# A change to a kernel

A Trainium2 kernel in raw Bass. Each change is traced through the code before it is run; then its result is given, and at the end why.

## The inputs

From the reference program:

~~~python
D_MODEL = 1024
BATCH = 1
SEQ = 256
DEPTH = 1
DEC_BATCH = 1
DEC_SEQ = 64
PAST_LEN = 256
CHUNK = 64
Q_BLOCK = 128
A_HEADS = 8
A_DH = 64
A_DV = 2 * A_DH
B_HEADS = 16
B_DH = 64
ROPE_THETA = 500000.0
ROPE_DIMS = A_DH // 4
N_GROUPS = 4
EXP_PER_GROUP = 8
N_EXPERTS = N_GROUPS * EXP_PER_GROUP
TOP_K = 2
D_EXPERT = 256
EPS = 1e-6
NEG_INF = -1e30
A_QW = 2 * A_HEADS * A_DH
A_KW = 2 * A_HEADS * A_DH
A_VW = A_HEADS * A_DV
B_W = B_HEADS * B_DH
IN_COLS = A_QW + A_KW + A_VW + 3 * B_W + 2 * D_MODEL
kernel_name = 'hybrid_diffattn_stickbreak_hmoe_stream_step'
_drawn_inputs = setup_inputs
def setup_inputs(seed: int = 0) -> dict:
    key = jax.random.key(seed)
    ks = jax.random.split(key, 32)
    f32 = jnp.float32
    def nrm(k, shape, scale):
        return jax.random.normal(k, shape, dtype=f32) * scale
    D = D_MODEL
    return {
        'x_prompt': nrm(ks[0], (BATCH, SEQ, D), 1.0),
        'x_sample': nrm(ks[1], (DEC_BATCH, DEC_SEQ, D), 1.0),
        'cache_a_k': nrm(ks[2], (DEPTH, DEC_BATCH, PAST_LEN, 2 * A_HEADS, A_DH), 1.0),
        'cache_a_v': nrm(ks[3], (DEPTH, DEC_BATCH, PAST_LEN, A_HEADS, A_DV), 1.0),
        'cache_b_k': nrm(ks[4], (DEPTH, DEC_BATCH, PAST_LEN, B_HEADS, B_DH), 1.0),
        'cache_b_v': nrm(ks[5], (DEPTH, DEC_BATCH, PAST_LEN, B_HEADS, B_DH), 1.0),
        'c_prompt': nrm(ks[6], (BATCH, D), 1.0),
        'c_sample': nrm(ks[7], (DEC_BATCH, D), 1.0),
        'norm1_g': 1.0 + nrm(ks[8], (DEPTH, D), 0.02),
        'norm2_g': 1.0 + nrm(ks[9], (DEPTH, D), 0.02),
        'w_ada': nrm(ks[10], (DEPTH, D, 6 * D), 0.5 * D ** -0.5),
        'b_ada': nrm(ks[11], (DEPTH, 6 * D), 0.02),
        'w_in': nrm(ks[12], (DEPTH, D, IN_COLS), D ** -0.5),
        'a_qnorm_g': 1.0 + nrm(ks[13], (DEPTH, A_DH), 0.02),
        'a_knorm_g': 1.0 + nrm(ks[14], (DEPTH, A_DH), 0.02),
        'a_lam_q1': nrm(ks[15], (DEPTH, A_DH), 0.1),
        'a_lam_k1': nrm(ks[16], (DEPTH, A_DH), 0.1),
        'a_lam_q2': nrm(ks[17], (DEPTH, A_DH), 0.1),
        'a_lam_k2': nrm(ks[18], (DEPTH, A_DH), 0.1),
        'a_subln_g': 1.0 + nrm(ks[19], (DEPTH, A_DV), 0.02),
        'w_oa': nrm(ks[20], (DEPTH, A_VW, D), A_VW ** -0.5),
        'w_ob': nrm(ks[21], (DEPTH, B_W, D), B_W ** -0.5),
        'w_out': nrm(ks[22], (DEPTH, D, D), D ** -0.5),
        'w_rg': nrm(ks[23], (DEPTH, D, N_GROUPS), D ** -0.5),
        'b_rg': nrm(ks[24], (DEPTH, N_GROUPS), 0.01),
        'w_re': nrm(ks[25], (DEPTH, D, N_EXPERTS), D ** -0.5),
        'b_re': nrm(ks[26], (DEPTH, N_EXPERTS), 0.01),
        'w1': nrm(ks[27], (DEPTH, N_EXPERTS, D, D_EXPERT), D ** -0.5),
        'w3': nrm(ks[28], (DEPTH, N_EXPERTS, D, D_EXPERT), D ** -0.5),
        'w2': nrm(ks[29], (DEPTH, N_EXPERTS, D_EXPERT, D), D_EXPERT ** -0.5),
    }
def setup_inputs(seed=0):
    import zlib
    import numpy as np
    out = dict(_drawn_inputs(seed))
    spreads = {}
    factors = {'cache_b_k': 7.11,
     'cache_b_v': 3.284,
     'norm1_g': 3.039,
     'norm2_g': 6.121,
     'a_qnorm_g': 8.0,
     'a_knorm_g': 2.926,
     'a_lam_q1': 7.977,
     'a_lam_k1': 8.0,
     'a_lam_q2': 8.0,
     'a_lam_k2': 8.0,
     'a_subln_g': 8.0,
     'b_rg': 8.0,
     'b_re': 8.0,
     'cache_a_k': 8.0,
     'cache_a_v': 8.0}
    for name, (base, spread) in spreads.items():
        noise = np.random.default_rng([zlib.crc32(name.encode()), seed]).standard_normal(out[name].shape)
        drawn = base * np.exp(spread * noise) if base else spread * noise
        out[name] = __import__('jax').numpy.asarray(drawn.astype(out[name].dtype))
    for name, factor in factors.items():
        out[name] = (out[name] * factor).astype(out[name].dtype)
    return out
~~~

## The kernel

This version passes the check below. Parts that the changes do not touch are left out, as marked.

~~~python
from contextlib import ExitStack
import numpy as np
import concourse.bass as bass
from concourse import mybir
P = 128
D = 1024
KD = D // P
SEQ, DEC, PAST = 256, 64, 256
TOK = SEQ + DEC
TILES = 3
PADDED = TILES * P
A_HEADS, B_PAIRS = 8, 8
GROUPS, PER_GROUP = 4, 8
EXPERTS = GROUPS * PER_GROUP
PAIRS = EXPERTS // 2
RING = 3
FE = 256
# ... lines 18 to 23 stand in the diff
ADA_COLS = 256
UNIT = 3 * P
MIX_COLS = 256
ALU = mybir.AluOpType
ACT = mybir.ActivationFunctionType
AX = mybir.AxisListType.X
# ... lines 30 to 33 left out
C_ID, C_TRI, C_LT, C_ROPEC, C_ROPES = 0, 128, 256, 384, 432
C_TOK, C_THR, C_W4, C_W8, C_E = 480, 483, 488, 492, 500
C_ALL = 532
def shape_constants():
# ... lines 38 to 48 left out
    c[:, C_ROPES:C_ROPES + 48] = np.concatenate([-sin, sin], 2).reshape(P, 48)
    c[:, C_TOK:C_TOK + 3] = pos
    c[:, C_THR:C_THR + MAX_ROUNDS] = np.arange(MAX_ROUNDS) * SLOTS
    c[:, C_W4:C_W4 + 4] = 4 - np.arange(4)
# ... lines 53 to 59 stand in the diff
    return P if t < 2 else DEC
def build(nc, t_in, t_out):
    g = t_in
    ctx = ExitStack()
    with ctx:
        def sem(name):
            return ctx.enter_context(nc.semaphore(name))
        top = nc.sbuf_base
        end = top + nc.sbuf_bytes_remaining
        def place(name, shape, dt, at):
            assert at + 4 * int(np.prod(shape[1:])) <= end, name
            return nc.alloc_sbuf_tensor_at(name, shape, dt, offset=at)
        cursor = [(top + 31) // 32 * 32]
        def take(name, shape, dt=F32):
            at = cursor[0]
            cursor[0] += (4 * int(np.prod(shape[1:])) + 31) // 32 * 32
            return place(name, shape, dt, at)
        cst = take("cst", [P, C_ALL])
        ident = cst[:, C_ID:C_ID + P]
        tri_neg = cst[:, C_TRI:C_TRI + P]
        before = cst[:, C_LT:C_LT + P]
# ... lines 81 to 84 left out
        lam_rows = take("lam_rows", [P, 4, 64])
        lam_prod = take("lam_prod", [P, 2, 64])
        lam_sum = take("lam_sum", [P, 2])
        lam_exp = take("lam_exp", [P, 2])
        neg_lam = take("neg_lam", [P, 1])
        gqk = take("gqk", [P, 4, 64])
        vec_rows = take("vec_rows", [80, P])
        vec_cols = take("vec_cols", [P, 80])
        c_cols = take("c_cols", [P, KD, 32])
        lam_end = cursor[0]
        subln = take("subln", [P, 1])
        c_sig = take("c_sig", [80, P])
        mod = take("mod", [P, 48, 2])
        gain1 = take("gain1", [P, KD, 2])
# ... lines 99 to 105 left out
        x_sb = take("x_sb", [P, TILES, D])
        xnT = take("xnT", [P, KD, PADDED])
        hT_hi = take("hT_hi", [P, KD, PADDED], F32R)
        hT_lo = take("hT_lo", [P, KD, PADDED], F32R)
        oT_hi = take("oT_hi", [P, KD, TOK], F32R)
        oT_lo = take("oT_lo", [P, KD, TOK], F32R)
        hT_at = cursor[0] - 4 * (2 * KD * PADDED + 2 * KD * TOK)
        raw_at = cursor[0]
# ... lines 114 to 117 left out
        attn_at = cursor[0]
        stage = [take(f"stage{j}", [P, TILES, UNIT]) for j in range(2)]
# ... lines 120 to 136 left out
        osq = take("osq", [P, TILES, P])
        o_ss = take("o_ss", [P, 3])
        o_ln = take("o_ln", [P, 3])
# ... lines 140 to 153 stand in the diff
        b_vT = take("b_vT", [P, PADDED])
        b_v = [take(f"b_v{j}", [P, TILES, P]) for j in range(2)]
        b_ktok = [take(f"b_ktok{j}", [P, TILES, P]) for j in range(2)]
# ... lines 157 to 162 left out
        sig = [place(f"sig{m}", [P, TOK], F32, attn_at + 4 * TOK * m) for m in range(2)]
        sig_r = [place(f"sig_r{m}", [P, TOK], F32, attn_at + 4 * TOK * (2 + m)) for m in range(2)]
        late = attn_at + 16 * TOK
        g1b = place("g1b", [P, 2, D], F32, late)
        wtmp = place("wtmp", [P, TILES, MIX_COLS], F32, late + 8192)
        ew = []
        cursor[0] = ew_at = (end - RING * 2 * 4 * (2 * KD * FE + 2 * D)) // 32 * 32
        for q in range(2 * RING):
            ew.append((take(f"e{q}_w1", [P, KD, FE]), take(f"e{q}_w3", [P, KD, FE]), take(f"e{q}_w2", [P, 2, D])))
        ya, yb = (place(n, [P, TILES, D], F32, ew_at + 2 * 4 * (2 * KD * FE + 2 * D) * (j + 1)) for j, n in enumerate(("ya", "yb")))
        cursor[0] = hT_at
# ... lines 174 to 224 left out
        assert cursor[0] <= y_at + 8 * D
        ps = ctx.enter_context(nc.psum_tensor("ps", [P, 8, 512], F32))
        h2_dram = nc.dram_tensor("h2_rows", [PADDED, D], F32).ap()
        tab_dram = nc.dram_tensor("slot_table", [MAX_ROUNDS * SLOTS * EXPERTS, 3], F32).ap()
        y_dram = nc.dram_tensor("expert_rows", [1 + 2 * TOK, D], F32).ap()
        small_in = sem("small_in"); rows_in = sem("rows_in"); x_in = sem("x_in"); router_in = sem("router_in")
# ... lines 231 to 233 left out
        ada_in = [sem(f"ada_in{n}") for n in range(4)]; late_in = [sem(f"late_in{n}") for n in range(2)]
        ada_used = sem("ada_used"); late_used = sem("late_used")
        first_out = sem("first_out"); late_out = sem("late_out"); mod_T = sem("mod_T"); mod_ready = sem("mod_ready")
# ... lines 237 to 243 stand in the diff
        a_sq = sem("a_sq"); a_ss = sem("a_ss"); a_rs = sem("a_rs"); a_scaled = sem("a_scaled"); a_roped = sem("a_roped")
        a_stored = [sem(f"a_stored{j}") for j in range(2)]
        a_qkT = sem("a_qkT"); a_qkT_act = sem("a_qkT_act"); a_qkT_dve = sem("a_qkT_dve")
# ... lines 247 to 280 left out
        w_ada3 = g["w_ada"].rearrange("(k p) n -> p k n", p=P)
        prj3 = [g[n].rearrange("(k p) n -> p k n", p=P) for n in ("w_oa", "w_ob", "w_out")]
        def f32(ap):
            return ap.bitcast(F32)
        def ring_count(r, p):
            return r * len(range(p % RING, PAIRS, RING)) + p // RING + 1
# ... lines 287 to 330 stand in the diff
                sp.dma_start(kc[:], ks.rearrange("(t p) n -> p t n", p=P)[:, :, bass.ds(h * P, P)]).then_inc(s, 16)
                sp.dma_start(vc[:], vs.rearrange("(t p) n -> p t n", p=P)[:, :, bass.ds(h * P, P)]).then_inc(s, 16)
            def store(src_k, src_v, outs, h, s):
                kp, vp, kss, vss = outs
                for dst, src in ((kp, src_k), (vp, src_v)):
                    sp.dma_start(dst.rearrange("(t p) n -> p t n", p=P)[:, :, bass.ds(h * P, P)], src[:, 0:2, :]).then_inc(s, 16)
                for dst, src in ((kss, src_k), (vss, src_v)):
                    sp.dma_start(dst[:, bass.ds(h * P, P)], src[0:DEC, 2, :]).then_inc(s, 16)
            def a_cache_load(h, j, first):
                if not first:
# ... lines 341 to 343 left out
            def a_weights(h, j):
                sp.wait_ge(split_done, S_A + h + 1)
                load_unit(0, h + 2, j)
            def a_store(h, j):
                sp.wait_ge(a_roped, h + 1)
# ... lines 349 to 354 stand in the diff
            a_weights(1, 1)
            a_store(0, 0)
            for n in range(2):
# ... lines 358 to 365 left out
            for j in range(2):
                sp.wait_ge(split_done, S_A + 7 + j)
                load_prj(j, prj3[0] if j else w_in3[:, :, 6 * D:7 * D], 0)
# ... lines 369 to 375 left out
            def mix_loads(gate_col, prj, s0, c):
                for j in range(2):
                    units = sp.to_reg(s0 + 2 * c - 1 + j)
                    sp.wait_ge(small_in, 16)
# ... lines 380 to 422 left out
            def load_pair(r, p):
                q, after = p % RING, sp.to_reg(PAIRS * r + max(p, 2))
                sp.wait_ge(small_in, 16)
# ... lines 426 to 430 left out
                sp.wait_ge(small_in, 16)
# ... lines 432 to 439 left out
            count = sp.alloc_register("sp_rounds")
# ... lines 441 to 446 left out
            for t in range(2):
                sp.wait_ge(y_done, t + 1)
                sp.dma_start(t_out["y_prompt"][t * P:(t + 1) * P], x_sb[:, t, :]).then_inc(stored, 16)
            sp.wait_ge(y_sample_done, 1)
            sp.dma_start(t_out["y_sample"], x_sb[0:DEC, 2, :]).then_inc(stored, 16)
# ... lines 452 to 455 left out
        def _(pe):
            def bank(b):
                return ps[:, b, :]
            def mm3(out, lhs_hi, lhs_lo, rhs_hi, rhs_lo, first, last):
                nc.tensor.matmul(out, lhs_hi, rhs_hi, start=first, stop=False, skip_group_check=True)
                nc.tensor.matmul(out, lhs_hi, rhs_lo, start=False, stop=False, skip_group_check=True)
                return nc.tensor.matmul(out, lhs_lo, rhs_hi, start=False, stop=last, skip_group_check=True)
            def mm(out, lhs, rhs, first, last=True):
                return nc.tensor.matmul(out, lhs, rhs, start=first, stop=last, skip_group_check=True)
# ... lines 465 to 467 left out
            nc.tensor.transpose(ps[:, 0, 0:80], vec_rows[:], ident[0:80, 0:80]).then_inc(vecT_done, 1)
            pe.wait_ge(vec_ready, 1)
            def ada(buf, out, done):
                n = ADA_COLS // len(out)
                for k in range(KD):
                    for m in range(len(out)):
                        last = mm(out[m], c_cols[:, k, :], buf[:, k, m * n:(m + 1) * n], k == 0, k == KD - 1)
                last.then_inc(done, 1)
            def rows_to_columns(src, k, b):
# ... lines 477 to 503 stand in the diff
                ada(ada_late[n], [ps[32 * b:32 * b + 32, 7, 384:512] for b in (2 * n, 2 * n + 1)], late_used)
            def mix_part(c, s0, j, first):
                rhs_hi, rhs_lo, done, used = ((hT_hi, hT_lo, x_g, x_e), (oT_hi, oT_lo, x_o, x_mix))[j]
                pe.wait_ge(split_done, s0 + 2 * c + j + 1)
                if not first:
                    pe.wait_ge(used, (0 if s0 == S_MIXA else 8) + 2 * c)
                for m in range(2):
                    sl = slice(m * P, (m + 1) * P)
                    for k in range(KD):
                        last = mm3(ps[:, 2 * j + m, 0:TOK], w_hi[j][:, k, sl], w_lo[j][:, k, sl],
                                   rhs_hi[:, k, 0:TOK], rhs_lo[:, k, 0:TOK], k == 0, k == KD - 1)
                last.then_inc(done, 1)
            def gate(c, s0, first):
                mix_part(c, s0, 0, first)
            def mix(c, s0, first):
                if not first:
                    gate(c, s0, False)
                mix_part(c, s0, 1, first)
            def proj_tile(h, j, t, first):
                if t == 0:
                    pe.wait_ge(split_done, S_A + h + 1)
                if not first:
# ... lines 526 to 533 stand in the diff
            def a_iteration(h, j, P_on, qk_on, s1_on, o_on, cache_value):
                jq = 1 - j
                if P_on:
                    proj_tile(h, j, 0, isinstance(h, int) and h == 0)
                if o_on:
# ... lines 539 to 546 left out
                    for t, pairs in ((0, ((0, v[:, 0, :]),)), (1, ((1, v[:, 0, :]), (2, v[:, 1, :]))),
                                     (2, ((3, vc[:, 0, :]), (4, vc[:, 1, :]), (5, v[:, 2, :])))):
                        for n, (blk, rhs) in enumerate(pairs):
                            last = mm(ps[:, 7, t * P:(t + 1) * P], aT[:, blk * P:(blk + 1) * P], rhs,
# ... lines 551 to 739 left out
            for u in range(4):
                pe.wait_ge(split_done, S_OUT + u + 1)
                for t in range(TILES):
# ... lines 743 to 747 left out
                    for k in range(KD):
                        sl = slice(t * P, min((t + 1) * P, TOK))
# ... lines 750 to 826 left out
            def down(r, p):
# ... lines 828 to 834 left out
                for part in range(2):
                    for m in range(2):
                        for half in range(2):
                            c = slice(SLOTS * half, SLOTS * (half + 1))
                            last = mm(ps[c, 5 + part, :], hidT[j][:, m, c], ew[2 * q + half][2][:, m, part * 512:(part + 1) * 512],
# ... lines 840 to 850 left out
                        down(r, p - 1)
                    hid_T(r, p)
                down(r, PAIRS - 1)
# ... lines 854 to 859 stand in the diff
            def root(dst, tmp, src, n, done):
                A(tmp, src, ACT.Ln, bias=eps[:, 0:1], scale=1.0 / n)
                act.drain()
                A(dst, tmp, ACT.Exp, scale=-0.5).then_inc(done, 1)
            def norm_rows(scratch, added=None):
                for t in range(TILES):
                    if added is not None:
                        act.wait_ge(o_added, added + t)
                    A(scratch[:, t, :], x_sb[:, t, :], ACT.Square, accum_out=stat[:, t:t + 1])
                act.drain()
                root(rstd[:], stat_ln[:], stat[:], D, n_rstd)
            def norm_out():
# ... lines 872 to 903 stand in the diff
                    act.wait_ge(a_staged, 3 * h)
                    if not (isinstance(h, int) and h == 1):
                        act.wait_ge(a_ss, h - 1)
# ... lines 907 to 911 left out
                if loaded is not None:
                    split(jq, loaded, None if isinstance(h, int) and h == 0 else (a_proj, 3 * h),
                          MIX_COLS if isinstance(h, int) and h >= 7 else UNIT)
                def stage_out(t):
# ... lines 916 to 921 left out
                    A(stage[j][:, t, :], ps[:, t, 0:UNIT], ACT.Copy).then_inc(a_staged, 1)
                if P_on:
                    stage_out(0)
                if o_on:
                    act.wait_ge(a_pv, h - 2)
                    A(osq[:], ps[:, 7, 0:PADDED].rearrange("p (t c) -> p t c", t=TILES), ACT.Square).then_inc(a_osq, 1)
# ... lines 928 to 937 left out
                if o_on:
                    act.wait_ge(a_oT, h - 2)
                    A(oT_hi[:, bass.ds(h - 3, 1), :].rearrange("p a n -> p (a n)"), ps[:, 4, 0:TOK], ACT.Copy,
                      scale=subln[:, 0:1]).then_inc(a_ohi, 1)
                if qk_on:
                    act.wait_ge(a_qkT, h)
                    A(qkT[:, 0:512], ps[:, 3, :], ACT.Copy).then_inc(a_qkT_act, 1)
                if o_on:
                    act.wait_ge(late_used, 2 * h - 4)
                    A(late_rows[:, bass.ds((h - 3) * P, P)], ps[:, 7, 384:512], ACT.Copy).then_inc(late_out, 1)
                if P_on:
                    stage_out(2)
                if s1_on:
                    act.wait_ge(a_aT, h - 1)
                    A(aT[:, 0:512], ps[:, 3, :], ACT.Copy).then_inc(a_aT_act, 1)
# ... lines 953 to 966 left out
            def mix(c, s0, n0, next_loaded, first):
                for m in range(2):
# ... lines 969 to 971 left out
                    A(sig[m][:], ps[:, m, 0:TOK], ACT.Exp, scale=-1.0).then_inc(x_e, 1)
# ... lines 973 to 981 left out
            def b_iteration(p, j, P_on, z_on, w_on, loaded):
# ... lines 983 to 988 left out
                if P_on:
                    act.wait_ge(b_q, p + 1)
                    A(b_qT[j][:], ps[:, 0, 0:TOK], ACT.Copy, scale=0.125).then_inc(b_q_out, 1)
                if w_on:
                    act.wait_ge(b_o, p - 1)
                    A(oT_hi[:, bass.ds(p - 2, 1), :].rearrange("p a n -> p (a n)"), ps[:, 3, 0:TOK], ACT.Copy).then_inc(b_ohi, 1)
# ... lines 995 to 1010 left out
                if P_on:
# ... lines 1012 to 1014 left out
                    A(b_kT[j][:, 0:TOK], ps[:, 1, 0:TOK], ACT.Copy).then_inc(b_k_out, 1)
# ... lines 1016 to 1028 left out
            for s in range(2):
                act.wait_ge(gb_done, s + 1)
                A(g1b[:, s, :], ps[:, 4 + 2 * s:6 + 2 * s, :], ACT.Copy).then_inc(gb_ready, 1)
            act.wait_ge(x_mix, 16)
            A(oT_hi[:], xnT[:, :, 0:TOK], ACT.Copy).then_inc(m_hi, 1)
            for s in range(2):
                act.wait_ge(gb_done, s + 3)
                A(g2b[:, s, :], ps[:, 4 + 2 * s:6 + 2 * s, :], ACT.Copy).then_inc(gb_ready, 1)
# ... lines 1037 to 1041 left out
            for k in range(0, KD, 2):
                act.wait_ge(n_T, KD + k + 1)
                for s, sl in PADDED_SEQUENCES:
                    last = A(xnT[:, k, sl], ps[:, k, sl], ACT.Identity, scale=gain2[:, k, s:s + 1],
                             bias=mod[:, 24 + k, s:s + 1])
# ... lines 1047 to 1049 left out
            for t in range(TILES):
                for half in range(2):
                    act.wait_ge(r_T, 2 * t + half + 1)
                    A(h2tok[:, t, half * 512:(half + 1) * 512], ps[:, 2 + 2 * t + half, :], ACT.Copy).then_inc(r_rows, 1)
# ... lines 1054 to 1059 left out
            def columns_out(r, p):
                act.wait_ge(e_Ta, PAIRS * r + p + 1)
                act.wait_ge(e_h, PAIRS * r + p + 1)
                A(xgT[p % 2][:, 0:4, :], ps[:, 0, :].rearrange("p (k s) -> p k s", k=4), ACT.Copy).then_inc(e_xTa, 1)
            def expo(r, p):
                act.wait_ge(e_h, PAIRS * r + p + 3)
                act.wait_ge(e_hid, PAIRS * r + p + 1)
                A(h_e[p % 2][:], ps[:, 2 + p % 2, 0:FE], ACT.Exp, scale=-1.0).then_inc(e_exp, 1)
            def hid_out(r, p):
                act.wait_ge(e_hT, PAIRS * r + p + 3)
                act.wait_ge(e_y, PAIRS * r + p + 1)
                A(hidT[p % 2][:], ps[:, 4, 0:2 * P].rearrange("p (m s) -> p m s", m=2), ACT.Copy).then_inc(e_hTc, 1)
            def rows_out(r, p):
                act.wait_ge(e_y, PAIRS * r + p + 3)
                act.wait_ge(y_stored[p % 2], 16 * (8 * r + p // 2 + 1))
                A(y_sb[p % 2][:, 0:512], ps[:, 5, :], ACT.Copy, scale=row_w[:, p:p + 1]).then_inc(e_ya, 1)
# ... lines 1076 to 1087 left out
        def _(dve):
            V = nc.vector
            dve.wait_ge(c_act, 1)
            V.tensor_scalar(c_sig[64:80, :], c_sig[64:80, :], 1.0, None, ALU.add)
# ... lines 1092 to 1094 left out
            V.tensor_tensor(vec_rows[64:80, :], vec_rows[64:80, :], c_sig[64:80, :], ALU.mult).then_inc(c_dve, 1)
            dve.wait_ge(vecT_done, 1)
            V.tensor_copy(vec_cols[:], ps[:, 0, 0:80])
            V.memset(c_cols[:], 0.0)
# ... lines 1099 to 1111 stand in the diff
                    V.tensor_scalar(dst[:, t, :], x_sb[:, t, :], rstd[:, t:t + 1], None, ALU.mult).then_inc(n_scaled, 1)
            def norm_out():
                for k in range(1, KD, 2):
                    dve.wait_ge(n_T, k + 1)
                    V.tensor_copy(xnT[:, k, :], ps[:, 0 if k == KD - 1 else k, 0:PADDED]).then_inc(n_out_v, 1)
            def modulate(dst, src, k, gain, shift, sequences=SEQUENCES):
                for s, sl in sequences:
                    last = V.tensor_scalar(dst[:, k, sl], src[:, sl], gain[:, k, s:s + 1],
                                           mod[:, shift + k, s:s + 1], ALU.mult, ALU.add)
                return last
            def mod_columns(lo, parts, gain, scale_at, norm_at):
                for src in parts:
                    n = int(np.prod(src.shape[1:-1]))
# ... lines 1125 to 1131 stand in the diff
                V.scalar_tensor_tensor(gain[:], mod[:, scale_at:scale_at + KD, :], 1.0,
                                       vec_cols[:, norm_at:norm_at + KD].unsqueeze(2).broadcast_to([P, KD, 2]),
# ... lines 1134 to 1160 stand in the diff
                V.tensor_scalar(a_rec[:, 1, parts[0][0]:parts[-1][0] + 1], a_rec[:, 1, parts[0][0]:parts[-1][0] + 1],
                                neg_lam[:, 0:1], None, ALU.mult)
                for t, sl in parts:
                    V.tensor_scalar(amap[:, sl], probs[0][:, sl], a_rec[:, 0, t:t + 1], None, ALU.mult)
                dve.drain()
                for t, sl in parts:
                    last = V.scalar_tensor_tensor(amap[:, sl], probs[1][:, sl], a_rec[:, 1, t:t + 1], amap[:, sl],
                                                  ALU.mult, ALU.add)
                last.then_inc(a_comb, 1)
            def a_iteration(h, j, qk_on, s1_on, o_on, split_on):
                jq = 1 - j
                if qk_on:
                    dve.wait_ge(a_sq, h)
                    V.tensor_reduce(ss[:].rearrange("p (t n) -> p t n", t=TILES),
                                    sq[:].rearrange("p t (n c) -> p t n c", n=4), AX, ALU.add).then_inc(a_ss, 1)
                    dve.wait_ge(a_rs, h)
                    st = stage[jq][:, :, 0:256].rearrange("p t (n c) -> p t n c", n=4)
                    V.tensor_tensor(st, st, rs[:].rearrange("p (t n) -> p t n", t=TILES).unsqueeze(3).broadcast_to([P, TILES, 4, 64]),
                                    ALU.mult).then_inc(a_scaled, 1)
                if o_on:
                    dve.wait_ge(a_osq, h - 2)
                    V.tensor_reduce(o_ss[:], osq[:], AX, ALU.add).then_inc(a_oss, 1)
# ... lines 1183 to 1185 left out
                    V.tensor_tensor(o_n[:], ps[:, 7, 0:PADDED].rearrange("p (t c) -> p t c", t=TILES),
                                    o_rs[:].unsqueeze(2).broadcast_to([P, TILES, P]), ALU.mult).then_inc(a_on, 1)
                if s1_on:
# ... lines 1189 to 1191 left out
                    V.tensor_scalar(a_nmx[:, :, 2:3], a_mx[:, :, 2:3], -1.0, None, ALU.mult).then_inc(a_max[1], 1)
                    dve.wait_ge(a_exp[1], h - 1)
                    combine([(2, slice(384, 704))], 1)
                if o_on:
                    dve.wait_ge(a_ohi, h - 2)
                    dst = lambda x: x[:, bass.ds(h - 3, 1), :].rearrange("p a n -> p (a n)")
                    V.scalar_tensor_tensor(dst(oT_lo), ps[:, 4, 0:TOK], subln[:, 0:1], f32(dst(oT_hi)),
                                           ALU.mult, ALU.subtract).then_inc(a_olo, 1)
# ... lines 1200 to 1207 left out
                if qk_on:
# ... lines 1209 to 1214 left out
                    V.tensor_scalar(a_nmx[:, :, 0:2], a_mx[:, :, 0:2], -1.0, None, ALU.mult).then_inc(a_max[0], 1)
# ... lines 1216 to 1225 left out
            def mix(c, s0, n0, split_next):
# ... lines 1227 to 1236 left out
                for m in range(2):
                    dst = xnT[:, bass.ds(2 * c + m, 1), 0:TOK].rearrange("p a n -> p (a n)")
                    if n0:
                        V.tensor_tensor(sig_r[m][:], sig_r[m][:], ps[:, 2 + m, 0:TOK], ALU.mult)
                        dve.drain()
                        V.tensor_tensor(dst, dst, sig_r[m][:], ALU.add).then_inc(x_mix, 1)
                    else:
                        V.tensor_tensor(dst, sig_r[m][:], ps[:, 2 + m, 0:TOK], ALU.mult).then_inc(x_mix, 1)
# ... lines 1245 to 1253 left out
            def b_iteration(p, j, P_on, z_on, w_on, split_on, stored):
                jz = 1 - j
                if w_on:
                    dve.wait_ge(b_ohi, p - 1)
                    dst = lambda x: x[:, bass.ds(p - 2, 1), :].rearrange("p a n -> p (a n)")
                    V.tensor_tensor(dst(oT_lo), ps[:, 3, 0:TOK], f32(dst(oT_hi)), ALU.subtract).then_inc(b_olo, 1)
                if split_on:
                    split(S_B + p + 1, jz, MIX_COLS if isinstance(p, int) and p >= 7 else UNIT)
                if z_on:
# ... lines 1263 to 1266 left out
                    V.scalar_tensor_tensor(z_sp[1][:], ps[:, 6:8, 0:192], 0.0, z_na[1][:], ALU.max, ALU.add).then_inc(b_sp, 1)
# ... lines 1268 to 1270 left out
                    V.tensor_copy(b_ktok[jz][:], ps[:, 2, 0:PADDED].rearrange("p (t c) -> p t c", t=TILES)).then_inc(b_tk_out, 1)
# ... lines 1272 to 1274 left out
                    V.tensor_copy(b_v[jz][:], ps[:, 3, 0:PADDED].rearrange("p (t c) -> p t c", t=TILES)).then_inc(b_v_out, 1)
# ... lines 1276 to 1293 left out
            V.tensor_tensor(oT_lo[:], xnT[:, :, 0:TOK], f32(oT_hi[:]), ALU.subtract).then_inc(m_ready, 1)
            for u in range(4):
                for t in range(TILES):
# ... lines 1297 to 1299 left out
                    sl = slice(u * MIX_COLS, (u + 1) * MIX_COLS)
                    V.tensor_tensor(wtmp[0:r, t, :], ps[0:r, t + 3 * (u % 2), 0:MIX_COLS], g1b[0:r, t // 2, sl], ALU.mult)
                    dve.drain()
                    V.tensor_tensor(x_sb[0:r, t, sl], x_sb[0:r, t, sl], wtmp[0:r, t, :], ALU.add).then_inc(o_added, 1)
# ... lines 1304 to 1307 left out
            for k in range(1, KD, 2):
                dve.wait_ge(n_T, KD + k + 1)
                modulate(xnT, ps[:, 0 if k == KD - 1 else k, :], k, gain2, 24, PADDED_SEQUENCES).then_inc(n_out_v, 1)
# ... lines 1311 to 1326 left out
            V.tensor_tensor(lsub[:], lg[:, :, 0:4], bc(gmax[:], 4), ALU.subtract).then_inc(r_sub, 1)
# ... lines 1328 to 1345 left out
            V.tensor_tensor(e2[:], m2[:], m1[:], ALU.subtract).then_inc(r_e2, 1)
            for n, eh in enumerate((eh1, eh2)):
                dst = E1[n][:].rearrange("p t (g e) -> p t g e", g=GROUPS)
# ... lines 1349 to 1351 left out
            V.memset(M[DEC:P, 2, :], 0.0).then_inc(r_M, 1)
# ... lines 1353 to 1390 left out
            def swiglu(r, p):
# ... lines 1392 to 1400 left out
                V.tensor_tensor(hid[j][:], h_s[j][:], ps[:, 2 + j, FE:2 * FE], ALU.mult).then_inc(e_hid, 1)
            def rows_out(r, p):
                dve.wait_ge(e_y, PAIRS * r + p + 3)
                dve.wait_ge(y_stored[p % 2], 16 * (8 * r + p // 2 + 1))
                V.tensor_scalar(y_sb[p % 2][:, 512:1024], ps[:, 6, :], row_w[:, p:p + 1], None, ALU.mult).then_inc(e_yv, 1)
# ... lines 1406 to 1423 left out
            for t in range(2):
# ... lines 1425 to 1429 left out
                V.tensor_tensor(x_sb[:, t, :], x_sb[:, t, :], ya[:, t, :], ALU.add).then_inc(y_done, 1)
        @block.gpsimd
        def _(pool):
# ... lines 1433 to 1443 left out
            def rope(m, j, v_free):
# ... lines 1445 to 1458 left out
                G.tensor_tensor(x16, rope_x[:], rope_y[:], ALU.add).then_inc(a_roped, 1)
# ... lines 1460 to 1512 left out
            def gather(r, p):
# ... lines 1514 to 1518 left out
                G.indirect_dma_start(xg[p % RING][:], None, h2_dram,
                                     bass.IndirectOffsetOnAxis(ap=idx[:, p:p + 1], axis=0),
                                     bounds_check=PADDED - 1, oob_is_err=False).then_inc(gathered[p % RING], 16)
# ... lines 1522 to 1552 left out
            for t in (0, 2, 1):
                for n, dst in enumerate((ya, yb)):
                    first, r = 1 + n * TOK + t * P, rows_of(t)
                    pool.dma_start(dst[0:r, t, :], y_dram[first:first + r]).then_inc(back[t], 16)
# ... lines 1557 to 1561 left out
            G.tensor_tensor(x_sb[0:DEC, 2, :], x_sb[0:DEC, 2, :], ya[0:DEC, 2, :], ALU.add).then_inc(y_sample_done, 1)
# ... lines 1563 to 1586 left out
~~~

## The check

Each version is built for the chip and then run in the instruction-level simulator with its race detector on. The run must end, and the outputs must be finite and agree with the reference within bounds. A version can fail by a data race, a semaphore race, a deadlock, NaN or inf, wrong values, a read of memory that it has not written, or a refusal by the build. The simulator fills memory that was never written with NaN and refuses most reads of bytes that still belong to an earlier tile.

## Change 1, to the kernel above

~~~diff
--- before.py
+++ after.py
@@ -18,6 +18,7 @@
 SLOTS = 64
 MAX_ROUNDS = TOK // SLOTS
 EPS = 1e-6
+ADA_GROUP = (0, 0, 0, 1, 1, 1, 2, 3)
 NEG = -1e30
 NO_ROW = 1 << 16
 LAM_INIT = 0.2
@@ -53,7 +54,6 @@
     c[:, C_W8:C_W8 + 8] = 8 - np.arange(8)
     c[:, C_E:C_E + 32] = np.arange(32)
     return c
-DVE_K = 5
 SEQUENCES = ((0, slice(0, SEQ)), (1, slice(SEQ, TOK)))
 PADDED_SEQUENCES = ((0, slice(0, SEQ)), (1, slice(SEQ, PADDED)))
 def rows_of(t):
@@ -140,14 +140,15 @@
         o_rs = take("o_rs", [P, 3])
         o_n = take("o_n", [P, TILES, P])
         a_end = cursor[0]
-        ada_buf = [place(f"ada_buf{n}", [P, KD, ADA_COLS], F32, hT_at + 4 * KD * ADA_COLS * n) for n in range(4)]
-        assert hT_at + 16 * KD * ADA_COLS <= raw_at
-        first_rows = place("first_rows", [P, 2, ADA_COLS], F32, hT_at + 16 * KD * ADA_COLS)
-        assert hT_at + 16 * KD * ADA_COLS + 8 * ADA_COLS <= raw_at
+        ada_at = [hT_at + 8 * D * k for k in range(5)] + [(end - 24 * D) // 32 * 32 + 8 * D * k for k in range(3)]
+        ada_first = [place(f"ada_first{k}", [P, 2 * D], F32, ada_at[k]) for k in range(KD)]
+        first_rows = place("first_rows", [P, D // 2], F32, ada_at[4] + 8 * D)
+        assert ada_at[4] + 8 * D + 2 * D <= raw_at
         late_rows = place("late_rows", [P, D], F32, hT_at - 4 * KD * PADDED)
         ada_late = [take(f"ada_late{n}", [P, KD, ADA_COLS]) for n in range(2)]
         cursor[0] = a_end
         xn = place("xn", [P, TILES, D], F32, attn_at)
+        h_full = place("h_full", [P, KD, PADDED], F32, attn_at)
         cursor[0] = attn_at
         b_qT = [take(f"b_qT{j}", [P, TOK]) for j in range(2)]
         b_kT = [take(f"b_kT{j}", [P, 640]) for j in range(2)]
@@ -237,7 +238,7 @@
         lam_dve = sem("lam_dve"); lam_act = sem("lam_act")
         n_rstd = sem("n_rstd"); n_scaled = sem("n_scaled"); n_T = sem("n_T")
         n_out_a = sem("n_out_a"); n_out_v = sem("n_out_v")
-        h_full = sem("h_full"); h_hi = sem("h_hi"); h_ready = sem("h_ready")
+        h_hi = sem("h_hi"); h_ready = sem("h_ready")
         split_hi = sem("split_hi"); split_done = sem("split_done");
         a_cache = [sem(f"a_cache{j}") for j in range(2)]
         a_proj = sem("a_proj"); a_staged = sem("a_staged")
@@ -287,44 +288,30 @@
         block = ctx.enter_context(nc.Block())
         @block.sync
         def _(sp):
-            sp.dma_start(cst[:], g["shape_constants"]).then_inc(small_in, 16)
             sp.dma_start(vec_rows[64:72, :], g["c_prompt"].rearrange("a (k p) -> (a k) p", p=P)).then_inc(small_in, 16)
             sp.dma_start(vec_rows[72:80, :], g["c_sample"].rearrange("a (k p) -> (a k) p", p=P)).then_inc(small_in, 16)
-            sp.dma_start(vec_rows[0:48, :], g["b_ada"].rearrange("(k p) -> k p", p=P)).then_inc(small_in, 16)
-            sp.dma_start(vec_rows[48:56, :], g["norm1_g"].rearrange("(k p) -> k p", p=P)).then_inc(small_in, 16)
-            sp.dma_start(vec_rows[56:64, :], g["norm2_g"].rearrange("(k p) -> k p", p=P)).then_inc(small_in, 16)
             def load_unit(base, h, j):
                 for n in range(3):
                     sp.dma_start(raw[j][:, :, n * P:(n + 1) * P],
                                  w_in3[:, :, bass.ds(base + n * D + h * P, P)]).then_inc(raw_loaded[j], 16)
-            def load_ada(c):
-                sp.dma_start(ada_buf[c % 4][:], w_ada3[:, :, c * ADA_COLS:(c + 1) * ADA_COLS]).then_inc(ada_in[c % 4], 16)
+            def load_first(k):
+                sp.dma_start(ada_first[k][:], w_ada3[:, k, 0:2 * D]).then_inc(ada_in[ADA_GROUP[k]], 16)
             def load_late(h, n):
                 if not (isinstance(h, int) and h == 0):
                     sp.wait_ge(late_used, 2 * h + n - 1)
                 sp.dma_start(ada_late[n][:], w_ada3[:, :, bass.ds((8 + 2 * h + n) * ADA_COLS, ADA_COLS)]).then_inc(late_in[n], 16)
-            load_ada(0)
-            load_ada(1)
-            sp.dma_start(x_sb[:, 0:2, :], g["x_prompt"][0].rearrange("(t p) d -> p t d", p=P)).then_inc(x_in, 16)
-            sp.dma_start(x_sb[0:DEC, 2, :], g["x_sample"][0]).then_inc(x_in, 16)
-            for n, name in enumerate(("a_lam_q1", "a_lam_k1", "a_lam_q2", "a_lam_k2")):
-                sp.dma_start(lam_rows[:, n, :], g[name].partition_broadcast(P)).then_inc(rows_in, 16)
-            for n in range(4):
-                sp.dma_start(gqk[:, n, :], g["a_qnorm_g" if n < 2 else "a_knorm_g"].partition_broadcast(P)).then_inc(rows_in, 16)
-            sp.dma_start(subln[:], g["a_subln_g"].rearrange("(p a) -> p a", a=1)).then_inc(rows_in, 16)
+            for k in range(6):
+                load_first(k)
+            load_unit(0, 0, 0)
+            for k in range(6, KD):
+                load_first(k)
+            load_unit(0, 1, 1)
             sp.dma_start(rw[:, :, 0:4], g["w_rg"].rearrange("(k p) n -> p k n", p=P)).then_inc(router_in, 16)
             sp.dma_start(rw[:, :, 4:36], g["w_re"].rearrange("(k p) n -> p k n", p=P)).then_inc(router_in, 16)
             sp.dma_start(rb[:, 0:4], g["b_rg"].rearrange("(a n) -> a n", a=1)).then_inc(router_in, 16)
             sp.dma_start(rb[:, 4:36], g["b_re"].rearrange("(a n) -> a n", a=1)).then_inc(router_in, 16)
             sp.wait_ge(zero_ready, 1)
             sp.dma_start(tab_dram.rearrange("(p n) a -> p (n a)", p=P), zero[:]).then_inc(tab_zero, 16)
-            load_ada(2)
-            load_ada(3)
-            load_unit(0, 0, 0)
-            for c in range(4, 8):
-                sp.wait_ge(ada_used, c - 3)
-                load_ada(c)
-            load_unit(0, 1, 1)
             def load_prj(j, src, c):
                 sp.dma_start(raw[j][:, :, 0:MIX_COLS], src[:, :, bass.ds(c * MIX_COLS, MIX_COLS)]).then_inc(raw_loaded[j], 48)
             def cache(kc, vc, ks, vs, h, s):
@@ -349,6 +336,7 @@
                 store(stage[j][:, :, P:2 * P], stage[j][:, :, 2 * P:3 * P],
                       [t_out[n] for n in ("a_k_prompt", "a_v_prompt", "a_k_sample", "a_v_sample")], h, a_stored[j])
             sp.wait_ge(n_T, KD)
+            sp.wait_ge(ada_used, KD)
             a_cache_load(0, 0, True)
             a_cache_load(1, 1, True)
             a_weights(0, 0)
@@ -477,27 +465,24 @@
                 for t in range(TILES):
                     last = nc.tensor.transpose(ps[:, b, t * P:(t + 1) * P], src[:, t, k * P:(k + 1) * P], ident)
                 return last
-            def first_chunks(i):
-                for two in range(2):
-                    for j in (2 * two, 2 * two + 1):
-                        pe.wait_ge(ada_in[j], 16 * (i + 1))
-                    for k in range(KD):
-                        for j in (2 * two, 2 * two + 1):
-                            last = mm(ps[32 * j:32 * j + 32, 7, i * ADA_COLS:(i + 1) * ADA_COLS], c_cols[:, k, :],
-                                      ada_buf[j][:, k, :], k == 0, k == KD - 1)
-                    last.then_inc(ada_used, 2)
-            first_chunks(0)
+            def first_columns(ks):
+                for k in ks:
+                    pe.wait_ge(ada_in[ADA_GROUP[k]], 16 * ADA_GROUP.count(ADA_GROUP[k]))
+                    for j in range(4):
+                        last = mm(ps[32 * j:32 * j + 32, 7, :], c_cols[:, k, :], ada_first[k][:, j * 512:(j + 1) * 512],
+                                  k == 0, k == KD - 1)
+                    last.then_inc(ada_used, 1)
+            first_columns(range(3))
             pe.wait_ge(n_scaled, 3)
             for k in range(KD - 1):
                 rows_to_columns(xn, k, k).then_inc(n_T, 1)
             pe.wait_ge(n_out_a, 1)
             rows_to_columns(xn, KD - 1, 0).then_inc(n_T, 1)
+            first_columns(range(3, KD))
             pe.wait_ge(first_out, 1)
-            first_chunks(1)
-            pe.wait_ge(first_out, 2)
             pe.wait_ge(n_out_v, 3)
-            for n in range(4):
-                last = nc.tensor.transpose(ps[:, 5, n * P:(n + 1) * P], first_rows[:, n // 2, (n % 2) * P:(n % 2 + 1) * P], ident)
+            for m in range(4):
+                last = nc.tensor.transpose(ps[:, 5, m * P:(m + 1) * P], first_rows[:, m * P:(m + 1) * P], ident)
             last.then_inc(mod_T, 1)
             def ada_chunk(h, n):
                 pe.wait_ge(late_in[n], 16 * (h - 2))
@@ -526,8 +511,8 @@
                     pe.wait_ge(a_staged, 3 * h - 2 + t)
                 for k in range(KD):
                     sl = slice(t * P, (t + 1) * P)
-                    if first and t == 0 and k % 2 == 0:
-                        pe.wait_ge(h_ready, k // 2 + 1)
+                    if first and t == 0:
+                        pe.wait_ge(h_ready, k + 1)
                     last = mm3(ps[:, t, 0:UNIT], hT_hi[:, k, sl], hT_lo[:, k, sl], w_hi[j][:, k, :], w_lo[j][:, k, :],
                                k == 0, k == KD - 1)
                 last.then_inc(a_proj, 1)
@@ -854,6 +839,12 @@
         @block.scalar
         def _(act):
             A = nc.scalar.activation
+            act.dma_start(cst[:], g["shape_constants"]).then_inc(small_in, 16)
+            act.dma_start(vec_rows[0:48, :], g["b_ada"].rearrange("(k p) -> k p", p=P)).then_inc(small_in, 16)
+            act.dma_start(vec_rows[48:56, :], g["norm1_g"].rearrange("(k p) -> k p", p=P)).then_inc(small_in, 16)
+            act.dma_start(vec_rows[56:64, :], g["norm2_g"].rearrange("(k p) -> k p", p=P)).then_inc(small_in, 16)
+            act.dma_start(x_sb[:, 0:2, :], g["x_prompt"][0].rearrange("(t p) d -> p t d", p=P)).then_inc(x_in, 16)
+            act.dma_start(x_sb[0:DEC, 2, :], g["x_sample"][0]).then_inc(x_in, 16)
             nc.scalar.preload_act_table_set("natural_log_exp_and_others")
             act.wait_ge(small_in, 96)
             A(c_sig[64:80, :], vec_rows[64:80, :], ACT.Exp, scale=-1.0).then_inc(c_act, 1)
@@ -872,32 +863,31 @@
                 for k in range(0, KD, 2):
                     act.wait_ge(n_T, k + 1)
                     A(xnT[:, k, :], ps[:, k, 0:PADDED], ACT.Copy).then_inc(n_out_a, 1)
+            for n, name in enumerate(("a_lam_q1", "a_lam_k1", "a_lam_q2", "a_lam_k2")):
+                act.dma_start(lam_rows[:, n, :], g[name].partition_broadcast(P)).then_inc(rows_in, 16)
+            for n in range(4):
+                act.dma_start(gqk[:, n, :], g["a_qnorm_g" if n < 2 else "a_knorm_g"].partition_broadcast(P)).then_inc(rows_in, 16)
+            act.dma_start(subln[:], g["a_subln_g"].rearrange("(p a) -> p a", a=1)).then_inc(rows_in, 16)
             act.wait_ge(setup_done, 1)
             act.wait_ge(x_in, 32)
             norm_rows(xn)
+            norm_out()
             act.wait_ge(lam_dve, 1)
             A(lam_exp[:], lam_sum[:], ACT.Exp).then_inc(lam_act, 1)
-            def modulation_rows(i):
-                act.wait_ge(ada_used, 4 * (i + 1))
-                A(first_rows[:, i, :], ps[:, 7, i * ADA_COLS:(i + 1) * ADA_COLS], ACT.Copy).then_inc(first_out, 1)
-            modulation_rows(0)
-            norm_out()
             def split(j, loaded, used, width=UNIT):
                 act.wait_ge(raw_loaded[j], loaded)
                 if used is not None:
                     act.wait_ge(*used)
                 A(w_hi[j][:, :, 0:width], raw[j][:, :, 0:width], ACT.Copy).then_inc(split_hi, 1)
             split(0, 48, None)
-            modulation_rows(1)
+            act.wait_ge(ada_used, KD)
+            A(first_rows[:], ps[:, 7, :], ACT.Copy).then_inc(first_out, 1)
             act.wait_ge(mod_ready, 1)
             act.wait_ge(n_out_v, 4)
-            for k in range(DVE_K, KD):
-                for s, sl in SEQUENCES:
-                    A(xnT[:, k, sl], xnT[:, k, sl], ACT.Identity, scale=gain1[:, k, s:s + 1], bias=mod[:, k, s:s + 1])
-            act.drain()
-            for k in range(0, KD, 2):
-                act.wait_ge(h_full, min(k + 2, DVE_K))
-                A(hT_hi[:, k:k + 2, :], xnT[:, k:k + 2, :], ACT.Copy).then_inc(h_hi, 1)
+            for k in range(KD):
+                for s, sl in PADDED_SEQUENCES:
+                    last = A(hT_hi[:, k, sl], xnT[:, k, sl], ACT.Identity, scale=gain1[:, k, s:s + 1], bias=mod[:, k, s:s + 1])
+                last.then_inc(h_hi, 1)
             def a_iteration(h, j, P_on, qk_on, s1_on, o_on, loaded, store_value):
                 jq = 1 - j
                 if qk_on:
@@ -1099,13 +1089,6 @@
             dve.drain()
             V.tensor_copy(c_cols[:, :, 0:2], vec_cols[:, 64:80].rearrange("p (s k) -> p k s", s=2)).then_inc(vec_ready, 1)
             dve.drain()
-            dve.wait_ge(rows_in, 144)
-            for n in range(2):
-                V.tensor_tensor(lam_prod[:, n, :], lam_rows[:, 2 * n, :], lam_rows[:, 2 * n + 1, :], ALU.mult)
-            V.tensor_scalar(gqk[:, 0:2, :], gqk[:, 0:2, :], 0.125, None, ALU.mult)
-            V.tensor_scalar(subln[:], subln[:], 1.0 - LAM_INIT, None, ALU.mult)
-            dve.drain()
-            V.tensor_reduce(lam_sum[:], lam_prod[:], AX, ALU.add).then_inc(lam_dve, 1)
             def scale_rows(dst, n0):
                 dve.wait_ge(n_rstd, n0)
                 for t in range(TILES):
@@ -1125,7 +1108,7 @@
                     dst = mod[:, lo:lo + n, :]
                     bias = vec_cols[:, lo:lo + n].unsqueeze(2).broadcast_to([P, n, 2])
                     if len(src.shape) == 4:
-                        dst, bias = (x.rearrange("p (j m) s -> p j m s", m=2) for x in (dst, bias))
+                        dst, bias = (x.rearrange("p (j m) s -> p j m s", m=4) for x in (dst, bias))
                     V.tensor_tensor(dst, src, bias, ALU.add)
                     lo += n
                 dve.drain()
@@ -1134,27 +1117,33 @@
                                        ALU.add, ALU.mult).then_inc(mod_ready, 1)
                 dve.drain()
             scale_rows(xn, 1)
+            norm_out()
+            dve.wait_ge(rows_in, 144)
+            for n in range(2):
+                V.tensor_tensor(lam_prod[:, n, :], lam_rows[:, 2 * n, :], lam_rows[:, 2 * n + 1, :], ALU.mult)
+            V.tensor_scalar(gqk[:, 0:2, :], gqk[:, 0:2, :], 0.125, None, ALU.mult)
+            V.tensor_scalar(subln[:], subln[:], 1.0 - LAM_INIT, None, ALU.mult)
+            dve.drain()
+            V.tensor_reduce(lam_sum[:], lam_prod[:], AX, ALU.add).then_inc(lam_dve, 1)
             dve.wait_ge(lam_act, 1)
             V.tensor_tensor(neg_lam[:], lam_exp[:, 1:2], lam_exp[:, 0:1], ALU.subtract)
             dve.drain()
             V.tensor_scalar(neg_lam[:], neg_lam[:], -LAM_INIT, None, ALU.add)
-            norm_out()
             def split(s, j, width=UNIT):
                 dve.wait_ge(split_hi, s + 1)
                 V.tensor_tensor(w_lo[j][:, :, 0:width], raw[j][:, :, 0:width], f32(w_hi[j][:, :, 0:width]),
                                 ALU.subtract).then_inc(split_done, 1)
             split(0, 0)
             dve.wait_ge(mod_T, 1)
-            mod_columns(0, [ps[:, 5, i * 256:(i + 1) * 256].rearrange("p (m j s) -> p j m s", m=2, j=4)[:, :, :, 0:2] for i in range(2)],
+            mod_columns(0, [ps[:, 5, :].rearrange("p (m j s) -> p j m s", m=4, j=4)[:, :, :, 0:2]],
                         gain1, 8, 48)
             dve.wait_ge(n_out_a, 4)
             dve.wait_ge(n_out_v, 4)
-            for k in range(DVE_K):
-                modulate(xnT, xnT[:, k, :], k, gain1, 0).then_inc(h_full, 1)
-            for n in range(4):
-                ks = slice(2 * n, 2 * n + 2)
-                dve.wait_ge(h_hi, n + 1)
-                V.tensor_tensor(hT_lo[:, ks, :], xnT[:, ks, :], f32(hT_hi[:, ks, :]), ALU.subtract).then_inc(h_ready, 1)
+            for k in range(KD):
+                modulate(h_full, xnT[:, k, :], k, gain1, 0, PADDED_SEQUENCES)
+                dve.drain()
+                dve.wait_ge(h_hi, k + 1)
+                V.tensor_tensor(hT_lo[:, k, :], h_full[:, k, :], f32(hT_hi[:, k, :]), ALU.subtract).then_inc(h_ready, 1)
             def combine(parts, f):
                 V.reciprocal(a_rec[:, :, parts[0][0]:parts[-1][0] + 1], a_sum[:, :, parts[0][0]:parts[-1][0] + 1])
                 dve.drain()
~~~

### Trace

1. The hunks in order.
 - `ADA_GROUP` maps eight row blocks to four semaphores; `DVE_K` goes.
 - `ada_buf` becomes eight `ada_first` tiles: five from `hT_at`, three at the end of SBUF. `first_rows` becomes [P, 512]. A new `h_full` tile is placed at `attn_at`.
 - Semaphore `h_full` goes.
 - SP: small loads leave; `load_first` and `load_unit` are reordered; `ada_used` KD is waited before the cache loads.
 - PE: `first_columns` into bank 7, four transposes into bank 5; `h_ready` counts to 8.
 - ACT: issues small, x and row loads; `norm_out` comes earlier; `hT_hi` is written directly.
 - DVE: lambda work moves later; the first `mod_columns` uses m=4; `h_full` feeds `hT_lo`.

2. Placement near hT. `hT_hi` and `hT_lo` take 12288 bytes each and `oT_hi` and `oT_lo` 10240 each, 45056 in all. `ada_first[0..4]` end at 40960 and `first_rows` at 43008, inside `raw_at`. ACT writes `hT_hi` after `act.wait_ge(ada_used, KD)` and `mod_ready`, and DVE writes `hT_lo` after `mod_T`. All PE reads of those tiles precede both signals, so this overlay is ordered.

3. Tiles 5 to 7 occupy the last 24576 bytes. Could the late weights or caches overwrite them? `sp.wait_ge(ada_used, KD)` precedes those loads and holds until the eighth block was consumed. The expert ring lies there too; part of its waits is left out. Where `zero` lies is also left out.

4. Load counts. `small_in`: two from SP, four from ACT, 6*16 = 96, matching `act.wait_ge(small_in, 96)`. `x_in` is 32 and `rows_in` is 9*16 = 144. `ADA_GROUP` counts 3, 3, 1, 1, so PE waits for 48, 48, 16, 16. Each is the full total of its semaphore, so partial DMA completions cannot meet it. The Trainium skill's DMA page requires full counts for this reason.

5. PSUM in `first_columns`. At k=0, j=0..3 start four groups in partitions 0-31, 32-63, 64-95 and 96-127 of bank 7, 512 fp32 columns each, exactly one bank. k=3 continues after transposes in banks 0 to 6 and again 0, and k=7 stops. Does one start flag erase another group? The Trainium skill's PSUM page gives the zero region as bank by quadrant, so the four groups stay separate. ACT reads bank 7 at `ada_used` 8.

6. Modulation indices. Row 32j+s, column m*128+p of `first_rows` is modulation column 512j+128m+p. After transpose m it stands at bank 5 column 128m+32j+s. The view `(m j s)` with m=4, j=4 gives s=32, sliced to 2, ordered j m s; `dst` is `(j m) s` with m=4. Chunk 4j+m is correct, and n = 16. Bank 5 is free since PE waits `n_out_v` 3, the copy of k=5. Rows with s of 2 or more come from the zeros of `c_cols`.

7. Cycle check. PE transposes k=0..6, needs `n_out_a` 1 for k=7, and ACT gives it in `norm_out` before touching lambda. DVE finishes `norm_out` before `rows_in` and gives `lam_dve`; ACT answers with `lam_act`, then `split_hi`. DVE subtracts the split and waits `mod_T`; ACT copies `first_rows`, PE transposes, DVE gives `mod_ready`. No cycle.

8. The hi/lo loop. For k=0 ACT writes both ranges of `hT_hi` and increments `h_hi` to 1; DVE writes `h_full[:, 0]`, drains, waits 1, subtracts, and gives `h_ready` 1. k=4 uses 5, k=7 uses 8. PE waits `h_ready` k+1. Padded columns come from `norm_out`, which copies all 384. Rounding differences between the engines are absorbed by `hT_lo`. ACT rereading its own even columns is ordered through `first_out`, PE, `mod_T` and `mod_ready`.

9. `h_full` at `attn_at` is 8*384*4 = 12288 bytes. It shares the place of `xn`, whose PE reads end at `n_T` 8, before DVE passes `n_out_v` 4. `stage0` and `stage1` take bytes 0 to 9216; ACT fills a stage only after `a_proj`, which follows PE's eight `h_ready` waits. That part is closed.

10. Bytes 9216 to 12288 hold `h_full[:, 6]` and `h_full[:, 7]`, 1536 bytes each. Whose are they in the attention phase? The declarations right after `stage` are left out. The printed `sp.wait_ge(n_T, KD)` stands immediately before `a_cache_load(0, 0, True)` and `a_cache_load(1, 1, True)`. `n_T` KD says that the last read of `xn` is done. The following weight loads go to `raw`, outside `xn`, and `ada_late` starts at `a_end`, at or past 12288 by stage, `osq` and `o_n` alone. The cache tiles are the targets for which that wait has a purpose, which points to them lying in this tail.

11. Are cache DMAs ordered against the new tile? SP issues them after `n_T` 8 and `ada_used` 8. DVE writes `h_full[:, 6:8]` later, after ACT's `first_out`, PE's `mod_T` and its own `mod_columns`. Before those writes DVE waits on `h_hi`, `mod_T`, `n_out_a` and `n_out_v`, none of which reflects a cache load. SP waits on neither `h_ready` nor `mod_ready` there. The old code did not write this area after `n_T`. With a cache tile in bytes 9216 to 12288, the DMA write and the DVE write or read have no order.

12. Weighing. The accumulation, chunk order and counts close, with no deadlock found. The open place is the tail of `h_full` under the cache loads, still guarded by the wait meant for `xn`, which is now too early. The exact cache address is unseen, so the inference is strong but not certain. The forecast is a data race between the cache DMA and the Vector engine on `h_full`.

Verdict before the run: it fails with a data race (chance of passing: 38 in 100).

### Result

The version failed with a data race.

~~~text
RaceCondition: Single-core race (core 0)
WRITE(h_full_126) without proper synchronization with prior op WRITE(a_kc0_87) that updates a_cache0 to 16, but this WRITE only waited on a_cache0 >= 0. The prior op is SDMA packets on HWDGE queue of SP (qSPDynamicHW) engines 0,1,2,3,4,5,6,7,8,9,10,11,12,13,14,15 (#21 on engine 0).
Prior Instruction I-252 :  SP DMACopy wait:S[ada_used]>=8 out=[dt.float32@a_kc0_87_set:[[256, 128], [128, 2], [1, 128]]] in=[dt.float32@in_cache_a_k_set:[[1024, 128], [131072, 2], [1, 128]]] queue=qSPDynamicHW mode=Copy oob_is_err=True cce_op=AluOpType.bypass single_packet=False ant_dge_precooked=True  update:S[a_cache0]+=16
Current Instruction I-5615 : DVE TensorScalarPtr out=[dt.float32@h_full_126_set+2304:[[3072, 128], [1, 256]]] in=[dt.float32@xnT_74_set+2304:[[3072, 128], [1, 256]], dt.float32@gain1_65_set+12:[[16, 128], [1, 1]], dt.float32@mod_64_set+12:[[96, 128], [1, 1]]] op0=AluOpType.mult reverse0=False op1=AluOpType.add reverse1=False apply_transpose=False is_tensor_scalar_addr=False is_scalar_tensor_tensor=False is_tensor_tensor_scan=False negate_second_output=False 
~~~

## Why change 1 failed

Another version passed the same check. Against the failing version:

~~~diff
--- before.py
+++ after.py
@@ -148,7 +148,7 @@
         ada_late = [take(f"ada_late{n}", [P, KD, ADA_COLS]) for n in range(2)]
         cursor[0] = a_end
         xn = place("xn", [P, TILES, D], F32, attn_at)
-        h_full = place("h_full", [P, KD, PADDED], F32, attn_at)
+        h_full = place("h_full", [P, KD, PADDED], F32, attn_at + 4 * (2 * TILES * UNIT + 8 * P))
         cursor[0] = attn_at
         b_qT = [take(f"b_qT{j}", [P, TOK]) for j in range(2)]
         b_kT = [take(f"b_kT{j}", [P, 640]) for j in range(2)]
~~~

The rule, from the message: a DMA's write and a Vector write of the same bytes need an ordering wait. `h_full = place("h_full", [P, KD, PADDED], F32, attn_at)` covers 12288 bytes per partition. The two `stage` tiles fill 2*4608 = 9216. The printed write `h_full_126_set+2304` has element offset 2304 = 6*384, byte 9216: it is `h_full[:, 6]`, prompt columns. `a_kc0` must overlap that write; its declaration is left out, so its exact start is likely right after the stages.

SP issues I-252 after `sp.wait_ge(n_T, KD)` and `sp.wait_ge(ada_used, KD)`. I-5615 on the Vector engine follows `mod_T`, which does not order it against the DMA, and it never waits on `a_cache0` ("only waited on a_cache0 >= 0"). In the earlier kernel modulation wrote `xnT` in place, so the `n_T` wait, which ends the reads of `xn`, protected the cache load.

The repair's `attn_at + 4 * (2 * TILES * UNIT + 8 * P)` is 13312 bytes: past the stages and 4096 more, likely four 1024-byte cache tiles. It cures the overlap; `h_full` no longer shares bytes with `a_kc0`.

A chip could give wrong results (not run): the Trainium skill's overview calls unsynchronised access to one memory a real hazard. A Vector write after the DMA destroys head 0's cached keys; a DMA landing between the write and the subtract spoils `hT_lo`.

The trace in hindsight. The forecast was right. Steps 10 and 11 decided it: the tail beyond byte 9216, and no cache wait on the Vector engine.

Step 10, "stands immediately before `a_cache_load(0, 0, True)`": false, `sp.wait_ge(ada_used, KD)` lies between. Step 11, "The old code did not write this area after `n_T`": false as worded, since the old cache loads wrote there after that wait; the old modulation did not.

Step 10 guessed the cache address from the wait's purpose; the message settles that `a_kc0` overlaps `h_full[:, 6]`. Step 9's `a_proj` wait before `stage_out` rests on left-out lines, as does where `zero` lies in step 3. The repaired version passing leaves the simulator no complaint about the other overlays.

To carry over. When a change places a new tile over an old scratch area, list every DMA already issued into that area, and check that its wait covers the new tile's last access, not merely the old one's.
